# A change to a kernel

A Trainium2 kernel in raw Bass. Each change is traced through the code before it is run; then its result is given, and at the end why.

## The inputs

From the reference program:

~~~python
D_MODEL = 1024
BATCH = 1
SEQ = 256
DEPTH = 2
HEAD_DIM = 64
N_HEADS = 4
BRANCH_WIDTH = N_HEADS * HEAD_DIM
N_BRANCHES = 4
Q_BLOCK = 128
RMS_EPS = 1e-6
DSW_PATTERNS = ((128, 1), (512, 4), (2048, 16))
MLA_Q_RANK = 192
MLA_KV_RANK = 128
MLA_NOPE_DIM = 64
MLA_ROPE_DIM = 32
MLA_V_DIM = 64
ROPE_THETA = 10000.0
NSA_CMP_BLOCK = 32
NSA_CMP_STRIDE = 16
NSA_CMP_HIDDEN = 128
NSA_SEL_BLOCK = 64
NSA_TOP_N = 16
NSA_WINDOW = 512
NSA_KV_DIM = 64
NSA_FORCE_SCORE = 1e9
N_ALIBI_HEADS = 8
D_IN = sum(w for _, w in IN_SPLITS)
N_MIXERS = 2
N_ATTN_LAYERS = (DEPTH + 1) // 2
N_RWKV_LAYERS = DEPTH // 2
DA_HEADS = 8
DA_HEAD_DIM = D_MODEL // (2 * DA_HEADS)
DA_QBLOCK = 128
RMS_EPS_2 = 1e-5
RW_HEAD = 64
RW_HEADS = D_MODEL // RW_HEAD
RW_DECAY_LORA = max(32, int(round(1.8 * D_MODEL ** 0.5 / 32)) * 32)
RW_AAA_LORA = max(32, int(round(1.8 * D_MODEL ** 0.5 / 32)) * 32)
RW_MV_LORA = max(32, int(round(1.3 * D_MODEL ** 0.5 / 32)) * 32)
RW_GN_EPS = 64e-5
MOE_GROUPS = 4
def setup_inputs(seed=0):
    out = dict(first_inputs(seed))
    for name, value in second_inputs(seed + 1).items():
        if name != "x":
            out[name + "_2"] = value
    return out
def setup_inputs(seed=0):
    import zlib
    import numpy as np
    out = dict(_drawn_inputs(seed))
    spreads = {}
    factors = {'mla_q_norm': 7.563,
     'mla_kv_norm': 4.418,
     'nsa_b1': 8.0,
     'nsa_b2': 6.786,
     'b_merge': 8.0,
     'attn_subln_g_2': 6.259,
     'rw_w1_2': 8.0,
     'rw_w2_2': 8.0,
     'rw_a0_2': 5.66,
     'rw_k_k_2': 8.0,
     'rw_k_a_2': 7.034,
     'rw_lnx_g_2': 22.492,
     'rw_lnx_b_2': 24.318,
     'moe_rg_b_2': 8.0,
     'moe_re_b_2': 8.0}
    for name, (base, spread) in spreads.items():
        noise = np.random.default_rng([zlib.crc32(name.encode()), seed]).standard_normal(out[name].shape)
        drawn = base * np.exp(spread * noise) if base else spread * noise
        out[name] = __import__('jax').numpy.asarray(drawn.astype(out[name].dtype))
    for name, factor in factors.items():
        out[name] = (out[name] * factor).astype(out[name].dtype)
    return out
~~~

## The kernel

This version passes the check below. Parts that the changes do not touch are left out, as marked.

~~~python
import math
from contextlib import ExitStack
import numpy as np
import concourse.bass as bass
from concourse import mybir
F = mybir.dt.float32
ALU = mybir.AluOpType
ACT = mybir.ActivationFunctionType
AX = mybir.AxisListType.X
ADD, SUB, MUL, MAX, MIN = ALU.add, ALU.subtract, ALU.mult, ALU.max, ALU.min
P = 128
S = 256
D = 1024
NT = 2
KT = 8
# ... lines 16 to 25 left out
ALPHA = 4.0 ** 0.25
# ... lines 27 to 83 left out
class Done:
    def __init__(self, sem):
        self.sem, self.n, self.at, self.known = sem, 0, {}, False
    def one(self, name=None):
        self.n += 1
        if name is not None:
            self.name(name)
        return self.sem, 1
# ... lines 92 to 97 left out
    def name(self, name):
        assert not self.known or self.at[name] == self.n, (name, self.at[name], self.n)
        self.at[name] = self.n
    def __call__(self, name):
        return self.sem, self.at[name] if self.known else 1
    def all(self):
        return self.sem, self.n
class Tally:
# ... lines 106 to 108 left out
    bn_stats = bn_aggr = tensor_reduce = reciprocal = tensor_copy = memset = tensor_tensor_scan = dma_start = take
# ... lines 110 to 122 left out
        self.tiles, self.of = tiles, {}
# ... lines 124 to 146 left out
        k, _, count = self.at.get(name, (0, None, 16))
# ... lines 148 to 164 left out
def wcols(ap, kt, w):
    return ap[:, 0:kt * w].rearrange("p (k n) -> p k n", k=kt)
def memory(nc, T, out, ctx):
# ... lines 168 to 176 left out
    m.ps = Slots([ctx.enter_context(nc.psum_tensor(f"ps{i}", [P, 1024], F))[:, :] for i in range(4)])
# ... lines 178 to 182 left out
    m.rows_landed, m.end_rows_landed, m.stored = sem("rows_landed"), sem("end_rows_landed"), sem("stored")
# ... lines 184 to 186 left out
    m.hT = sb("hT", 2 * D).rearrange("p (k s) -> p k s", k=KT)
# ... lines 188 to 205 left out
    m.idn = tab["idn"]
    m.vec = sb("vec", T["vecs"].shape[1])
    m.row = sb("row", T["rows"].shape[1])
    m.rw36 = sb("rw36", 2 * KT * 36)
    m.lnr = sb("lnr", 2 * D).rearrange("p (a d) -> p a d", a=2)
    VO, RO = vec_layout(), row_layout()
    def vcol(name, k=0, parts=slice(0, P)):
        return m.vec[parts, VO[name] + k:VO[name] + k + 1]
    def rrow(name, w, off=0):
        return m.row[:, RO[name] + off:RO[name] + off + w]
    def sml(name, w):
        if name not in m.small_at:
            if m.small_next + w > 256:
                m.small_next = 0
            m.small_at[name] = m.small_next
            m.small_next += w
        o = m.small_at[name]
        return m.small[:, o:o + w]
    m.vcol, m.rrow, m.sml, m.VO = vcol, rrow, sml, VO
# ... lines 225 to 309 left out
    r.st = carve(512).rearrange("p (k n) -> p k n", k=KT)
# ... lines 311 to 317 left out
    r.rT, r.kk, r.aT = (big() for _ in range(3))
# ... lines 319 to 327 left out
def tensor_program(t, m):
    pe, act, dve, pool = m.pe, m.act, m.dve, m.pool
    tab, idn, hT, x = m.tab, m.idn, m.hT, m.x
    ps = m.ps
    ps.restart()
    def mm(lst, name=None):
        for n, (o, l, r, first, last) in enumerate(lst):
            i = t.matmul(o, l, r, start=first, stop=last, skip_group_check=True)
            if n == len(lst) - 1:
                i.then_inc(*pe.one(name))
# ... lines 338 to 345 left out
    def tr(lst, name=None):
        for n, (o, a, e) in enumerate(lst):
            i = t.transpose(o, a, e)
            if n == len(lst) - 1:
                i.then_inc(*pe.one(name))
    def tile(name, *free):
        p, old = ps.take(name, *free)
        for engine, done in old:
            t.wait_ge(*engine(done))
        return p
# ... lines 356 to 362 left out
    def attn(T, score, vals, *ready):
        def scores():
            for i in (1, 0):
                p = tile(f"{T} score{i}", (dve, f"{T} sc{i}"))
                for engine, done in ready:
                    t.wait_ge(*engine(done))
# ... lines 369 to 388 left out
    def first_layer(l):
# ... lines 390 to 470 left out
        t.wait_ge(*dve(L + "b cq normed"))
# ... lines 472 to 540 left out
        for i in (1, 0):
            p = tile(L + f"n tr{i}", (act, L + f"n pt{i}"))
            t.wait_ge(*act(L + f"n exp{i}"))
            tr([(p[:, 0:P], m.Pb[i][:, 0:P], idn)], L + f"n tr{i}")
# ... lines 545 to 569 left out
        for u in range(4):
            o = p[:, u * 256:(u + 1) * 256]
            lst.append((o, tab["upp"], sp[0][:, u * 256:(u + 1) * 256], True, False))
            lst.append((o[:, P:256], tab["one"], sp[1][:, u * P:(u + 1) * P], False, True))
# ... lines 574 to 594 left out
        for i in range(NT):
            p = tile(L + f"out{i}", (dve, L + f"x{i}"))
            ws = [wcols(m.w(L + f"wout{half}"), KT, 512) for half in range(2)]
# ... lines 598 to 609 left out
    def final_norm(i):
        p = tile(f"fn{i}", (act, f"fn{i} out a"), (dve, f"fn{i} out b"))
        t.wait_ge(*dve(f"fn{i} x"))
        tr([(p[:, k * P:(k + 1) * P], x[:, i, k * P:(k + 1) * P], idn) for k in range(KT)], f"fn{i}")
# ... lines 614 to 640 stand in the diff
        def opened(n, first, last, *free):
            if first:
                tile(n, *free)
                ps.held.add(ps.of[n])
# ... lines 645 to 648 left out
        def proj_qk(name, half, *cs):
            n = f"da {name}{half}"
            p = opened(n, cs[0] == 0, cs[-1] == 3, (act, n))
            mm(proj_T(wcols(m.w(n), KT, 512), hT, KT, [(p[:, c * 256:(c + 1) * 256], slice(c * P, (c + 1) * P)) for c in cs]),
               n if cs[-1] == 3 else None)
        def proj_v(half, i, ks=range(KT)):
            n = f"da v{half}"
            done = i == 1 and ks[-1] == KT - 1
            p = opened(n, i == 0 and ks[0] == 0, done, (act, n))
            t.wait_ge(*act(f"fn{i} out a"))
            t.wait_ge(*dve(f"fn{i} out b"))
            mm([(p[:, i * 512:(i + 1) * 512], hT[:, k, i * P:(i + 1) * P], wcols(m.w(n), KT, 512)[:, k, :], k == 0, k == KT - 1)
                for k in ks], n if done else None)
# ... lines 662 to 668 left out
        def turned(g, i):
            n = f"da{g}{i} "
            a = (d.Sb, d.S2)[g % 2][i][:, 0:2 * P * (i + 1)]
            p = tile(n + "tr", (act, n + "pt"))
            t.wait_ge(*dve(n + "a"))
            tr([(p[:, c * P:(c + 1) * P], a[:, c * P:(c + 1) * P], idn) for c in range(2 * (i + 1))], n + "tr")
# ... lines 675 to 685 left out
        def oT(i, half):
            name = f"da oT{i}{half}"
            p = tile(name, (act, name + " out a"), (dve, name + " out b"))
            t.wait_ge(*dve(f"da o{i}{half} normed"))
            tr([(p[:, (k // 2 * 4 + k % 2) * P:(k // 2 * 4 + k % 2 + 1) * P], d.o[:, i, (4 * half + k) * P:(4 * half + k + 1) * P], idn)
                for k in range(4)], name)
        def out(i, half, halves=range(2)):
            product("da", d.oT, i, range(4 * half, 4 * half + 4), act(f"da oT{i}{half} out a"), dve(f"da oT{i}{half} out b"), halves=halves)
# ... lines 694 to 744 left out
    def moe(l):
# ... lines 746 to 775 left out
        def before_first(pr):
# ... lines 777 to 779 left out
            else:
                t.wait_ge(*act(N + "all in"))
# ... lines 782 to 785 left out
        def several(pr, before, R):
# ... lines 787 to 807 left out
            t.wait_ge(*act(N + "all in"))
# ... lines 809 to 846 left out
            for i, buf in enumerate((psum[1], psum[0])):
                for r in range(R):
                    if i == 0:
                        t.wait_ge(*(dve(N + W + "yb1") if r == 1 else act(N + W + "yb0" if r < R - 2 else N1 + "all in")))
# ... lines 851 to 859 left out
        def any_number(pr, before):
# ... lines 861 to 864 left out
            t.wait_ge(*dve(N + "all in"))
            t.wait_ge(*act(N + "all in"))
            for w in wg:
                t.wait_ge(*m.w.landed(w))
            for a in range(2):
                bufs = (psum[0], psum[1]) if a else (pg, pt)
                lst = [(dst[:, n * 256:(n + 1) * 256], gv[k // 2][:, k % 2, a * D + c * 512 + n * P:a * D + c * 512 + (n + 1) * P],
                        hT[:, k, :], k == 0, k == KT - 1)
# ... lines 873 to 882 left out
            for a in range(2):
                h3 = e.hid[a].rearrange("p (k s) -> p k s", k=4)
                if a:
                    t.wait_ge(*act(N1 + "all in"))
# ... lines 887 to 896 left out
            t.wait_ge(*dve(N1 + "all in"))
        def up_to_cap(pr, before):
            N, N0, N1 = M + f"{pr} ", M + f"{pr - 1} ", M + f"{pr + 1} "
            wg, wd = [N + f"gu{q}" for q in range(4)], [N + f"dn{q}" for q in range(2)]
            dv = [wcols(m.w(w), 2, 2 * D) for w in wd]
# ... lines 902 to 905 left out
            t.wait_ge(*dve(N + "all in"))
            t.wait_ge(*act(N + "s gu"))
            tr([(psum[0][:, k * P:(k + 1) * P], e.gu[:, k * P:(k + 1) * P], idn) for k in range(4)], N + "s guT")
            next_four(pr, pt, N + "s ")
            t.wait_ge(*dve(N + "s hs"))
            for q in range(2):
                t.wait_ge(*m.w.landed(wd[q]))
                mm_to([(psum[0][64 * n + 32 * a:64 * n + 32 * a + 32, 512:1024], e.hs[:, 2 * q + kk, a, :],
                        dv[q][:, kk, a * D + n * 512:a * D + (n + 1) * 512], q + kk == 0, q + kk == 2)
                       for kk in range(2) for n in range(2) for a in range(2)], before + 26 + 6 * q, N + f"dn{q}")
            t.wait_ge(*act(N1 + "all in"))
# ... lines 917 to 924 left out
        def rare(pr, before, origin):
            N = M + f"{pr} "
            with t.bass.body(N + "rare", parent=origin, valid_engines=[t.engine]):
# ... lines 928 to 937 left out
                with t.bass.body(N + "more", valid_engines=[t.engine]):
# ... lines 939 to 942 left out
                        several(pr, before, 3)
                        t.br(N + "over").branch_hint(back)
                    with t.bass.body(N + "any", valid_engines=[t.engine]):
                        back = t.mark_branch_hint_location()
# ... lines 947 to 952 stand in the diff
        gates_T(psum[1][:, 0:512], M + "first gatesT")
        starts = []
        for pr in range(E // 2):
# ... lines 956 to 972 left out
        mm([((pg, pt)[a][:, 512 * n:512 * n + 512], tab["one"][32 * a:32 * a + 1, :], e.ends[a][:, 512 * n:512 * n + 512], True, True)
            for a in range(2) for n in range(2)], M + "end rows")
        ps.restart()
        ps.free = [((dve, M + "end"), (act, M + "experts"))] * 4
# ... lines 977 to 983 left out
    def rwkv():
# ... lines 985 to 987 left out
        for i in range(NT):
            t.wait_ge(*dve(f"moe0 ln{i}"))
            for half, p in enumerate(ins):
                tr([(p[:, (k % 4) * 256 + i * P:(k % 4) * 256 + i * P + P], x[:, i, k * P:(k + 1) * P], idn)
                    for k in range(4 * half, 4 * half + 4)], f"rw in{half}" if i else None)
        def proj(name, ready, src, halves=range(2)):
            for half in halves:
# ... lines 995 to 998 left out
                mm(proj_T(wcols(m.w(n), KT, 512), src, KT, [(p[:, c * 256:(c + 1) * 256], slice(c * P, (c + 1) * P)) for c in range(4)]), n)
        p = tile("rw k0", (act, "rw k0"))
        t.wait_ge(*m.w.landed("rw k0"))
        w = wcols(m.w("rw k0"), KT, 512)
# ... lines 1003 to 1007 left out
        lv = wcols(m.w("rw lora1"), KT, 288)
# ... lines 1009 to 1014 left out
        mm([o for k in range(KT) for o in ((p[0:64, 0:256], lv[:, k, 0:64], r.xb[:, k, :], k == 0, k == 7),
                                           (p[64:128, 512:768], lv[:, k, 64:128], r.xc[:, k, :], k == 0, k == 7))], "rw wa")
        for half in range(2):
# ... lines 1018 to 1036 left out
        ln = r.xx[:, 0:2, :]
        for n0 in range(0, 4, 2):
            p = tile(f"rw kk{n0}", (dve, f"rw kk{n0} out"))
            t.wait_ge(*dve("rw ln"))
# ... lines 1041 to 1051 left out
        t.wait_ge(*dve("rw rk"))
# ... lines 1053 to 1087 left out
        t.wait_ge(*dve("rw kk out"))
# ... lines 1089 to 1120 left out
        for i in range(NT):
            t.wait_ge(*act(f"rw{i} mv out"))
# ... lines 1123 to 1187 left out
        def oT(i, half):
            name = f"rw oT{i}{half}"
            p = tile(name, (act, name + " out"))
            t.wait_ge(*dve(f"rw o{i}{half} normed"))
# ... lines 1192 to 1233 left out
def vector_program(v, m):
    pe, act, dve, pool = m.pe, m.act, m.dve, m.pool
    tab, x, ps, sml, vcol, rrow = m.tab, m.x, m.ps, m.sml, m.vcol, m.rrow
    def after_own():
        if dve.n:
            v.wait_ge(*dve.all())
    def tt(o, a, b, op, name=None):
        after_own()
        v.tensor_tensor(o, a, b, op).then_inc(*dve.one(name))
    def ts(o, a, s1, s2, op0, op1, name=None):
        after_own()
        if op1 is None:
            v.tensor_scalar(o, a, s1, None, op0).then_inc(*dve.one(name))
        else:
            v.tensor_scalar(o, a, s1, s2, op0, op1).then_inc(*dve.one(name))
    def stt(o, a, s, b, op0, op1, name=None):
        after_own()
        v.scalar_tensor_tensor(out=o, in0=a, scalar=s, in1=b, op0=op0, op1=op1).then_inc(*dve.one(name))
    def red(o, a, op, name=None):
        after_own()
        v.tensor_reduce(o, a, AX, op).then_inc(*dve.one(name))
    def rec(o, a, name=None):
        after_own()
        v.reciprocal(o, a).then_inc(*dve.one(name))
    def cp(o, a, name=None):
        after_own()
        v.tensor_copy(o, a).then_inc(*dve.one(name))
    def ms(o, val, name=None):
        after_own()
        v.memset(o, val).then_inc(*dve.one(name))
    def spread(n, a, name):
        st, mv = sml(f"{n} st", 12), sml(f"{n} mv", 2)
        for half in range(2):
            after_own()
            v.bn_stats(st[:, 6 * half:6 * half + 6], a[:, 512 * half:512 * half + 512]).then_inc(*dve.one())
        after_own()
        v.bn_aggr(mv, st).then_inc(*dve.one())
        ts(mv[:, 1:2], mv[:, 1:2], 1e-5, None, ADD, None, name)
        return mv
# ... lines 1273 to 1323 left out
    def first_layer(l):
# ... lines 1325 to 1441 left out
        ts(f.kcd, p[:, 0:32], vcol("nb2", l), None, ADD, None)
        ms(f.vcb, 0.0)
        for u in range(4):
            r = slice(32 * u, 32 * u + 32)
# ... lines 1446 to 1465 left out
        for s in range(2):
# ... lines 1467 to 1469 left out
            stt(lg[s], zb[s], -1.0, zb[s], MUL, MAX, L + f"d abs{s}")
        tt(o4, o4, bc(gg[2], [P, 8, 64]), MUL)
        tt(y8, y8, o4, ADD)
        for s in range(2):
            w = S - s * P
            v.wait_ge(*act(L + f"d ln{s}"))
            stt(sp[s], zb[s], 0.0, lg[s], MAX, ADD)
            tt(zb[s], zb[s], sp[s], SUB)
            sp4 = sp[s].rearrange("p (u n) -> p u n", u=4)
            tt(sp4, sp4, bc(tab[f"st{s}"].unsqueeze(1), [P, 4, w]), MUL, L + "d sp" if s else None)
# ... lines 1480 to 1483 left out
        tt(zb[0], zb[0], ps(L + "d sum0"), SUB, L + "d s0")
        v.wait_ge(*pe(L + "d sum1"))
        tt(zb[1], zb[1], ps(L + "d sum1")[:, 0:512], SUB, L + "d s1")
        v.wait_ge(*act(L + "d exp"))
        for s in range(2):
            w = S - s * P
            l4 = lg[s].rearrange("p (u n) -> p u n", u=4)
            tt(l4, l4, bc(tab[f"st{s}"].unsqueeze(1), [P, 4, w]), MUL, L + "d a" if s else None)
# ... lines 1492 to 1498 left out
    def final_norm(i):
        n = f"fn{i}"
        ss = sml(n, 1)
# ... lines 1502 to 1505 left out
        v.wait_ge(*act(n + " rms"))
        rec(ss, ss)
        v.wait_ge(m.rows_landed, 16)
# ... lines 1509 to 1530 stand in the diff
        v.wait_ge(*pe(f"{n} oT{i}"))
        cp(dst[:, 4:8, i * P:(i + 1) * P], ps(f"{n} oT{i}")[:, 512:1024].rearrange("p (k s) -> p k s", k=4), f"{n} oT{i} out b")
    def diff_attention():
        d = m.diff
        lam = sml("da lam", 4)
# ... lines 1536 to 1541 left out
        tt(lam[:, 2:3], lam[:, 1:2], lam[:, 0:1], SUB)
        ts(d.lneg, lam[:, 2:3], 0.2, None, SUB, None)
        ts(d.sub, vcol("subln"), 0.8, None, MUL, None, "da sub")
        units = [(g, i) for g in range(4) for i in (1, 0)]
        def front(g, i):
            n = f"da{g}{i}"
            if g > 1:
                v.wait_ge(*pe(f"da{g - 2}{i} tr"))
# ... lines 1550 to 1560 left out
        def squares(i, half):
            o4, h4, ss = heads(i, half, d.o), heads(i, half, m.hb), sml(f"da o{i}{half}", 4)
# ... lines 1563 to 1566 left out
        def normed(i, half):
            o4, ss = heads(i, half, d.o), sml(f"da o{i}{half}", 4)
            v.wait_ge(*act(f"da o{i}{half} rms"))
            rec(ss, ss)
            tt(o4, o4, bc(ss.unsqueeze(2), [P, 4, 128]), MUL, f"da o{i}{half} normed")
# ... lines 1572 to 1581 left out
        normed(1, 0)
# ... lines 1583 to 1585 left out
        normed(0, 0)
# ... lines 1587 to 1590 left out
        oT_half(0, 0)
        back(*units[6])
        back(*units[7])
        for i in (1, 0):
# ... lines 1595 to 1601 stand in the diff
        mx, ix, m1, m2 = (a[:, i:i + 1] for a in (e.mx, e.ix, e.m1, e.m2))
        gl, el = lo[:, 0:4], lo[:, 4:36]
        def first_of(dst, val, rising, top):
            stt(eq, val, top, rising, ALU.is_ge, MUL)
            red(ix, eq, MAX)
            ts(dst, eq, ix, None, ALU.is_equal, None)
        v.wait_ge(*pe(M + f"route{i}"))
        tt(lo, ps(M + f"route{i}")[:, 0:36], rrow("mb", 36, 36 * l), ADD, M + f"logits{i}")
        red(mx, gl, MAX)
        g4, oh = eq[:, 0:4], e.g_oh[:, i]
        stt(g4, gl, mx, tab["rog"], ALU.is_ge, MUL)
# ... lines 1613 to 1617 left out
        stt(e2, e.k1[:, i], 2 * NEG, em, MUL, ADD)
# ... lines 1619 to 1621 left out
    def gate_in(l):
        e, M = m.moe, f"moe{l} "
        tt(e.ex[:, :, 0:4], e.lo[:, :, 0:4], bc(e.mx.unsqueeze(2), [P, 2, 4]), SUB)
        tt(e.m2, e.m2, e.m1, SUB, M + "gates in")
    def gates_of(l):
        e, M = m.moe, f"moe{l} "
# ... lines 1628 to 1632 left out
        rec(e.gp, e.gp)
        ts(e.m1, e.m2, 1.0, None, ADD, None)
        rec(e.m1, e.m1)
# ... lines 1636 to 1640 left out
    def moe(l):
        e, M = m.moe, f"moe{l} "
        acc, pos, gates, psum = e.acc, e.pos, e.gates, ps.tiles
# ... lines 1644 to 1648 left out
        def places(four, name=None):
            if four < E // 4:
                e4 = slice(4 * four, 4 * four + 4)
                tt(oh4, bc(pos[:, :, e4].unsqueeze(3), [P, 2, 4, CAP]), bc(io.unsqueeze(1).unsqueeze(1), [P, 2, 4, CAP]), ALU.is_equal)
# ... lines 1653 to 1658 stand in the diff
                    for h in range(2):
                        tt(og5[:, :, h], oh4[:, :, 2 * q:2 * q + 2, :], bc(gates[:, :, e2].unsqueeze(3), [P, 2, 2, CAP]), MUL,
                           name if q and h else None)
        def next_four(pr, buf, way):
# ... lines 1663 to 1670 left out
        def behind_oh():
            cnt, cnt2 = sml(M + "cnt", 16), sml(M + "cnt2", 16)
# ... lines 1673 to 1684 left out
        def based(pr):
            if pr == E // 2 - 1:
                for i in range(NT):
                    stt(acc[:, i, :], x[:, i, :], ALPHA, acc[:, i, :], MUL, ADD)
        def added(i, before, pr):
            if i:
                return dve.to(before + 32, M + f"{pr + 1} all in")
            return dve.to(before + 30, M + "acc0") if pr == E // 2 - 1 else dve.one()
        def several(pr, before, R):
# ... lines 1694 to 1697 left out
            e2 = slice(2 * pr, 2 * pr + 2)
# ... lines 1699 to 1708 left out
            src = (psum[0][:, 512:1024], psum[1][:, 0:512], psum[1][:, 512:1024])
            for r, (sg, hs) in enumerate(((e.sg, e.hs), *zip(e.sg2, e.hs2))[:R]):
                g5 = src[r].rearrange("p (k a c n) -> p k a c n", k=4, a=2, c=2)
# ... lines 1712 to 1722 left out
            after_own()
            v.tensor_tensor(acc[:, 0, :], acc[:, 0, :], psum[1], ADD).then_inc(*added(0, before, pr))
            v.wait_ge(*pe(N + "out"))
            after_own()
# ... lines 1727 to 1789 left out
        mv = spread(f"{M} 1", acc[:, 1, :], f"{M} var1")
# ... lines 1791 to 1794 left out
        v.wait_ge(*pe(M + "end rows"))
# ... lines 1796 to 1800 left out
        for half in range(2):
# ... lines 1802 to 1806 left out
    def rwkv():
        r = m.rw
        hT, xx, kT, kk, aT, Lc, lw, rT = m.hT, r.xx, r.kT, r.kk, r.aT, r.Lc, r.lw, r.rT
# ... lines 1810 to 1830 left out
        v.wait_ge(*act("rw kk"))
# ... lines 1832 to 1837 left out
        for k in range(KT):
            after_own()
            v.tensor_tensor_scan(Lc[:, k, :], tab["rst"], lw[:, k, :], 0.0, MUL, ADD).then_inc(*dve.one())
        tt(flat(lw), flat(Lc), flat(lw), SUB, "rw decay")
        ln = xx[:, 0:2, :]
        v.wait_ge(*pe("rw norm"))
        ts(ln, two(ps("rw norm"), 256), 1e-24, None, MAX, None, "rw norm")
        v.wait_ge(*act("rw ln"))
        rec(ln, ln, "rw ln")
        kk4 = kk.rearrange("p (h n) s -> p n h s", h=2)
        for n0 in range(0, 4, 2):
            v.wait_ge(*pe(f"rw kk{n0}"))
# ... lines 1850 to 1893 left out
        for i in range(NT):
            masked(i, "rk", ("rk", "mle"))
# ... lines 1896 to 1906 left out
        def norm(i, half, parts=(0, 1)):
            cols, heads = slice(512 * half, 512 * half + 512), slice(8 * half, 8 * half + 8)
# ... lines 1909 to 1913 left out
            if 0 in parts:
                red(mu, h8, ADD)
                ts(mu, mu, 1.0 / 64, None, MUL, None)
                tt(h8, h8, wide(mu), SUB)
# ... lines 1918 to 1923 left out
            rec(va, va)
# ... lines 1925 to 1927 left out
            tt(y, y, r.add[i][:, cols], ADD, n + " normed")
        def decayed(c, src):
            tt(r.S[c + 1].rearrange("p (k n) -> p k n", k=KT), src.rearrange("p (k n) -> p k n", k=KT),
# ... lines 1931 to 1941 left out
        def seen(i, rows):
            y4 = m.hb[rows, i, :].rearrange("p (k a n) -> p a k n", k=KT, a=2)
            v.wait_ge(*pe(f"rw{i} y1"))
            v.wait_ge(*act(f"rw{i} y0"))
            tt(y4, y4, ps(f"rw{i} y1")[rows].rearrange("p (a k n) -> p a k n", a=2, k=KT), ADD, f"rw{i} y1")
# ... lines 1947 to 1950 left out
        seen(0, slice(64, P))
# ... lines 1952 to 1954 left out
        reads(1)
        state(2)
        norm(0, 0, (1,))
        seen(1, slice(0, P))
# ... lines 1959 to 1965 stand in the diff
    moe(0)
    rwkv()
    moe(1)
def scalar_program(s, m):
    pe, act, dve = m.pe, m.act, m.dve
    T, tab, x, ps, sml, vcol = m.T, m.tab, m.x, m.ps, m.sml, m.vcol
    def after_own():
        if act.n:
            s.wait_ge(*act.all())
    def fn(o, a, f, name=None, bias=None, scale=1.0, acc=None):
        after_own()
        k = {"scale": scale}
        if bias is not None:
            k["bias"] = bias
        if acc is not None:
            k["accum_out"] = acc
        s.activation(o, a, f, **k).then_inc(*act.one(name))
    def cp(o, a, name=None):
        after_own()
        s.activation(o, a, ACT.Copy).then_inc(*act.one(name))
    def norm_in(l, i):
        n = f"norm{l}{i}"
        ss = sml(n, 1)
# ... lines 1989 to 1998 left out
        for k in range(4):
            fn(m.hT[:, k, i * P:(i + 1) * P], p[:, k * P:(k + 1) * P], ACT.Copy, n + " out a" if k == 3 else None,
               scale=vcol("norm_g", 8 * l + k))
    def exps(n, T, Sb, Pb, SL):
        mx, sm = sml(f"{T} mx{n}", 4), sml(f"{T} sm{n}", 4)
        s.wait_ge(*dve(f"{T} mx{n}"))
        for u in range(4):
            fn(Pb[:, u * SL:(u + 1) * SL], Sb[:, u * SL:(u + 1) * SL], ACT.Exp, f"{T} exp{n}" if u == 3 else None,
               bias=mx[:, u:u + 1], acc=sm[:, u:u + 1])
    def tile_out(name, dst, i):
        s.wait_ge(*pe(name))
        cp(dst[:, 0:4, i * P:(i + 1) * P], ps(name)[:, 0:512].rearrange("p (k s) -> p k s", k=4), name + " out a")
    def first_layer(l):
        f, L, gates = m.first, f"l{l} ", []
        tmp = f.tmp
        def sigmoid_of(n, done, c0=0, t0=0):
            s.wait_ge(*pe(L + n))
            s.wait_ge(*dve(done))
            fn(tmp[:, t0:t0 + 512].rearrange("p (t n) -> p t n", t=NT), two(ps(L + n), c0 + 256)[:, :, c0:c0 + 256], ACT.Sigmoid,
               L + (n if n.endswith("gate") else n[0] + " gate") + " sigmoid")
        def fill(n=2):
            for _ in range(n):
# ... lines 2021 to 2024 left out
                for c in range(2):
                    k = 2 * (g % 2) + c
                    fn(f.sgates[b][:, 1024 * half + k * 256:1024 * half + (k + 1) * 256], ps(n_)[:, c * 256:(c + 1) * 256], ACT.Sigmoid,
                       n_ + " out" if c else None, bias=vcol("bm", 32 * l + 8 * b + 4 * half + k))
# ... lines 2029 to 2032 left out
        def powers(T, was):
            for i in (1, 0):
                if was:
                    s.wait_ge(*pe(f"{was} tr{i}"))
                exps(str(i), T, m.Sb[i], m.Pb[i], P * (i + 1))
        def turned(T):
            for i in (1, 0):
                s.wait_ge(*pe(f"{T} tr{i}"))
# ... lines 2041 to 2053 left out
        cq, ss = f.cq, sml(L + "b ss", 4)
# ... lines 2055 to 2073 left out
        for half in range(2):
# ... lines 2075 to 2078 left out
        fn(f.cg, ps(L + "c v").rearrange("p (t n) -> p t n", t=NT)[:, :, 128:140], ACT.Exp, L + "c g", scale=-1.0)
# ... lines 2080 to 2084 left out
        fn(g2, g1, ACT.Exp, L + "c gelu", scale=-2.0 * 0.7978845608028654)
# ... lines 2086 to 2090 left out
        for i in (1, 0):
            s.wait_ge(*pe(L + f"s tr{i}"))
            exps(str(i), L + "n", m.Sb[i], m.Pb[i], 32)
        heads_out("d q", ((f.qT, "d qT"),))
        for i in (1, 0):
            s.wait_ge(*pe(L + f"n tr{i}"))
            cp(m.PTb[i][:, 0:P], ps(L + f"n tr{i}")[:, 0:P], L + f"n pt{i}")
# ... lines 2098 to 2103 left out
        for i in range(2):
            s.wait_ge(*dve(L + f"d abs{i}"))
            fn(lg[i], lg[i], ACT.Exp, scale=-1.0)
        for i in range(2):
            fn(lg[i], lg[i], ACT.Ln, L + f"d ln{i}", bias=1.0)
# ... lines 2109 to 2118 left out
    def final_norm(i):
        n, ss = f"fn{i}", sml(f"fn{i}", 1)
# ... lines 2121 to 2123 left out
        fn(ss, ss, ACT.Sqrt, n + " rms")
        tile_out(n, m.hT, i)
    def layer_norm(n, tiles):
        for i in tiles:
# ... lines 2128 to 2138 stand in the diff
        d, lam = m.diff, sml("da lam", 4)
        s.wait_ge(*dve("l1 merged1"))
        rows(0)
        for i in range(NT):
            final_norm(i)
        s.wait_ge(*dve("fn1 x"))
        rows(1)
# ... lines 2146 to 2160 left out
        def turned(g, i):
            n = f"da{g}{i} "
            s.wait_ge(*pe(n + "tr"))
            cp(d.PTb[i][:, 0:2 * P * (i + 1)], ps(n + "tr")[:, 0:2 * P * (i + 1)], n + "pt")
# ... lines 2165 to 2168 left out
        def rms(i, half):
            ss = sml(f"da o{i}{half}", 4)
            s.wait_ge(*dve(f"da o{i}{half} ms"))
            fn(ss, ss, ACT.Sqrt, f"da o{i}{half} rms")
        def oT_half(i, half):
            n = f"da oT{i}{half}"
            s.wait_ge(*pe(n))
            fn(d.oT[:, 4 * half:4 * half + 2, i * P:(i + 1) * P], ps(n)[:, 0:256].rearrange("p (k s) -> p k s", k=2), ACT.Copy,
               n + " out a", scale=d.sub)
# ... lines 2178 to 2209 left out
        values(*units[6])
        turned(*units[7])
        rms(1, 1)
        values(*units[7])
# ... lines 2214 to 2220 stand in the diff
        g4 = e.ex[:, :, 0:4]
        s.wait_ge(*dve(M + "gates in"))
        fn(g4, g4, ACT.Exp)
        fn(e.m2, e.m2, ACT.Exp, M + "gates exp")
# ... lines 2225 to 2229 left out
        def last(o, a, count, name):
            after_own()
            s.activation(o, a, ACT.Copy).then_inc(*act.to(count, name))
        def several(pr, before, R):
# ... lines 2234 to 2244 left out
            src = (psum[0][:, 512:1024], psum[1][:, 0:512], psum[1][:, 512:1024])
            for r, sg in enumerate((e.sg, *e.sg2)[:R]):
                g5 = src[r].rearrange("p (k a c n) -> p k a c n", k=4, a=2, c=2)
# ... lines 2248 to 2254 left out
            if R > 2:
                cp(e.yb, pg[:, 0:512], N + W + "yb0")
                s.wait_ge(*pe(N + "dn1"))
                last(e.yb2[1], psum[0][:, 0:512], before + 15, N1 + "all in")
            else:
                last(e.yb, pg[:, 0:512], before + 15, N1 + "all in")
# ... lines 2261 to 2264 left out
        act.name(M + "0 all in")
        for pr in range(E // 2):
# ... lines 2267 to 2271 left out
            with s.If(many != 0):
                most = s.value_load(e.flag2[0:1, pr:pr + 1], min_val=0, max_val=1)
                with s.If(most != 0):
                    for a in range(2):
                        bufs = (psum[0], psum[1]) if a else (pg, pt)
                        s.wait_ge(*pe(N + ("gu3" if a else "f gu0")))
                        s.wait_ge(*dve(N + "f hid0" if a else N + "all in"))
                        fn(e.hid[a], bufs[0], ACT.Sigmoid, N + f"f sig{a}")
                    next_four(pr, pg, N + "f ")
                    last(e.pad[0:1], tab["one"][0:1, 0:1], before + 15, N1 + "all in")
# ... lines 2282 to 2297 left out
            if pr == E // 2 - 3:
                for a, row in enumerate(e.ends):
                    s.dma_start(row, T["erows"][l, a:a + 1]).then_inc(m.end_rows_landed, 16)
        act.name(M + "experts")
        fn(e.pad[0:1], tab["one"][0:1, 0:1], ACT.Sqrt)
        ss, mv, y = sml(f"{M} ss0", 2), sml(f"{M} 1 mv", 2), e.acc[:, 0, :]
# ... lines 2304 to 2316 left out
    def rwkv():
# ... lines 2318 to 2331 left out
        fn(sml("rw tiny", 1)[0:1], m.tab["one"][0:1, 0:1], ACT.Sigmoid)
        for half in range(2):
            for n_, dst, bias in (("lw", r.lw, "w0"), ("aT", r.aT, "a0")):
                n = f"rw {n_}{half}"
                s.wait_ge(*pe(n))
                for c in range(4):
                    fn(dst[:, 4 * half + c, :], ps(n)[:, c * 256:(c + 1) * 256], ACT.Sigmoid, n if c == 3 else None,
                       bias=vcol(bias, 4 * half + c))
        for k in range(KT):
            fn(r.kk[:, k, :], r.kT[:, k, :], ACT.Copy, "rw kk" if k == KT - 1 else None, scale=vcol("kk", k))
        proj_out("r", r.rT)
        ln, sg = r.xx[:, 0:2, :], r.xx[:, 2:4, :]
        s.wait_ge(*dve("rw norm"))
        fn(ln, ln, ACT.Sqrt, "rw ln")
# ... lines 2346 to 2352 left out
        fn(flat(r.vt), flat(r.Lc), ACT.Exp, "rw e1", scale=dec)
        fn(flat(r.xb), flat(r.Lc), ACT.Exp, "rw e3", scale=-dec)
        fn(flat(r.lw), flat(r.lw), ACT.Exp, "rw e2", scale=dec)
# ... lines 2356 to 2359 left out
        for half in range(2):
# ... lines 2361 to 2373 left out
        for i in range(NT):
            out(i, "mv", B[i]["mv"])
# ... lines 2376 to 2387 left out
        for i in range(NT):
# ... lines 2389 to 2391 left out
            if i:
                fn(r.mu[1][0:1, 0:1], tab["one"][0:1, 0:1], ACT.Sqrt)
            out(i, "y0", m.hb[:, i, :], "")
        s.wait_ge(*m.pool("rw o1 ready"))
        rows(2)
# ... lines 2397 to 2400 left out
        def oT_half(i, half):
            n = f"rw oT{i}{half}"
            s.wait_ge(*pe(n))
            cp(r.oT[:, 4 * half:4 * half + 4, i * P:(i + 1) * P], ps(n)[:, 0:512].rearrange("p (k s) -> p k s", k=4), n + " out")
# ... lines 2405 to 2411 stand in the diff
    fn(sml("tiny", 1)[0:1], m.mT[0:1, 0, 0:1], ACT.Sqrt)
    for l in range(L1):
        first_layer(l)
    diff_attention()
    moe(0)
    rwkv()
    moe(1)
    for done, i, c in (("ln0", 0, slice(0, D)), ("ln1a", 1, slice(0, 512)), ("ln1", 1, slice(512, D))):
        s.wait_ge(*dve("moe1 " + done))
        s.dma_start(m.out[0, i * P:(i + 1) * P, c], x[:, i, c]).then_inc(m.stored, 16)
    s.wait_ge(m.stored, 48)
def gpsimd_program(g, m):
    pe, act, dve, pool = m.pe, m.act, m.dve, m.pool
    g.memset(m.mT[:, 0:2, :], 0.0).then_inc(*pool.one("zeros"))
    g.wait_ge(m.consts_landed, 32)
    for l in range(L1):
# ... lines 2428 to 2430 left out
        g.memset(m.first.blk.rearrange("p q a n -> p (q a n)"), 0.0).then_inc(*pool.one(L + "blk zero"))
    for l in range(2):
        M = f"moe{l} "
        n = "da" if l == 0 else "rw"
        g.wait_ge(*pe(n + " end"))
# ... lines 2436 to 2441 stand in the diff
                g.wait_ge(*dve(f"rw{i} n"))
                g.wait_ge(*pool.all())
                g.tensor_tensor(u3(d["Y"]), u3(d["n"]), bc(m.tab["i64"].unsqueeze(1), [P, 16, 64]), ADD).then_inc(*pool.one(f"rw{i} Y"))
            r = m.rw
            g.wait_ge(*dve("rw bonT"))
            g.wait_ge(*act("rw v1"))
            g.wait_ge(m.rows_landed, 16 * 3)
            g.wait_ge(*pe("rw1 ktok"))
            for i in range(NT):
                c, c3 = r.add[i], r.add[i].rearrange("p (h n) -> p h n", h=16)
                for o, a, b, op, name in ((c3, r.vt[:, i, :].rearrange("p (h n) -> p h n", h=16), bc(r.bon[:, i, :].unsqueeze(2), [P, 16, 64]), MUL, None),
                                          (c, c, m.lnr[:, 1, :], ADD, None), (c, c, r.gt[:, i, :], MUL, None),
                                          (r.gt[:, i, :], r.gt[:, i, :], m.lnr[:, 0, :], MUL, f"rw o{i} ready")):
                    g.wait_ge(*pool.all())
                    g.tensor_tensor(o, a, b, op).then_inc(*pool.one(name))
def sync_program(y, m):
    T, pe, act, dve = m.T, m.pe, m.act, m.dve
    ring, count, free = list(m.ring) + m.moe.lent + m.extra, [0] * (RING + MORE + SPARE), [None] * (RING + MORE + SPARE)
    order = list(range(RING))
    def slot(name, freed):
        k = order.pop(0)
        order.append(k)
        if free[k] is not None:
            for engine, done in free[k]:
                y.wait_ge(*engine(done))
# ... lines 2467 to 2475 left out
    def pieces(name, freed, *parts):
        k = slot(name, freed)
        for dst, src in parts:
            count[k] += 1
            y.dma_start(dst(ring[k]), src).then_inc(m.w.sems[k], 16)
        landing(k, name)
    def first_tables():
        n = 0
        for dst, src in ((m.row, T["rows"]), (m.tfirst, T["tfirst"]), (m.tab["cz0"], T["cz0"]), (m.tab["cz1"], T["cz1"]),
                         (m.rw36, T["wr"])):
            y.dma_start(dst, src).then_inc(m.first_landed, 16)
# ... lines 2487 to 2530 left out
        for half in range(2):
# ... lines 2532 to 2535 left out
    for half in range(2):
        cols(f"da wo{half}", T["attn_w_o_2"][0], 512 * half, 512, "da out0")
    def experts(l, ready, late=()):
        M = f"moe{l} "
# ... lines 2540 to 2554 left out
    for half in range(2):
# ... lines 2556 to 2559 left out
    for half in range(2):
        cols(f"rw r{half}", wr[0], 512 * half, 512, f"rw r{half}")
    for half in range(2):
# ... lines 2563 to 2570 left out
    for q, step in enumerate(("rw1 ak", "rw1 mv", "rw1 rb", "rw1 rk")):
# ... lines 2572 to 2578 left out
def program(nc, T, out):
    with ExitStack() as ctx:
# ... lines 2581 to 2583 left out
        for _ in range(2):
            for one in programs:
                one(Tally(), m)
                for done in m.engines:
                    done.n = 0
        for done in m.engines:
            done.known = True
# ... lines 2591 to 2600 left out
        @block.tensor
        def _(eng):
            tensor_program(eng, m)
        @block.vector
# ... lines 2605 to 2611 stand in the diff
    for n, w in _VECS:
        out[n] = o
        o += w
    return out
# ... lines 2616 to 2631 left out
def layout(i):
    def colmaj(a):
        return np.ascontiguousarray(a.reshape(-1, P).T)
    tabs = tables()
    qn = np.zeros((L1, 256), np.float32)
    qn[:, :192] = i["mla_q_norm"]
    v = {
        "norm_g": colmaj(i["norm_g"]), "qn": colmaj(qn), "kvn": colmaj(i["mla_kv_norm"]), "nb1": colmaj(i["nsa_b1"]),
# ... lines 2640 to 2646 stand in the diff
        "mb": np.concatenate([i["moe_rg_b_2"], i["moe_re_b_2"]], axis=1).reshape(-1), "nb2v": i["nsa_b2"][:, 1].reshape(-1),
    }
    vecs = np.concatenate([v[n] for n, _ in _VECS], axis=1)
    rows = np.tile(np.concatenate([r[n] for n, _ in _ROWS])[None], (P, 1))
    pairs = [(i["final_norm_g"], i["final_norm_g"])]
    pairs += [(i["ln1_g_2"][0], i["ln1_b_2"][0]), (i["ln1_g_2"][1], i["ln1_b_2"][1]), (i["rw_lnx_g_2"][0], i["rw_lnx_b_2"][0])]
    lrows = np.stack([np.tile(np.stack(p)[None], (P, 1, 1)) for p in pairs])
    common = [k for k in tabs if k not in FIRST_TABLES and k[0:2] != "cz"]
    arrays = {
        "x": i["x"], "vecs": vecs, "rows": rows, "lrows": lrows, "erows": np.stack([i["ln2_g_2"], i["ln2_b_2"]], axis=1),
# ... lines 2657 to 2690 left out
~~~

## The check

Each version is built for the chip and then run in the instruction-level simulator with its race detector on. The run must end, and the outputs must be finite and agree with the reference within bounds. A version can fail by a data race, a semaphore race, a deadlock, NaN or inf, wrong values, a read of memory that it has not written, or a refusal by the build. The simulator fills memory that was never written with NaN and refuses most reads of bytes that still belong to an earlier tile. The race detector takes semaphore waits and drains, with what follows from them, as order. Queue order serves between TensorE's matmuls and transposes, except in the row-tile case below; on another engine it does not order a compute instruction's write after an earlier compute instruction's read, whatever the distance. It also counts as data races, when nothing orders them, two engines on one PSUM bank and 32-partition quadrant, reads included; two matmuls from different row tiles of one tiling mode into one bank and quadrant; and two Pool instructions in which different Q7 cores both read or both write the same 16 partitions, the cores being counted from each operand's start partition. A wait on an engine's compute instruction covers its earlier compute instructions. Most reads of SBUF or PSUM bytes last written under another tensor's name are refused, padding included.

## Change 1, to the kernel above

~~~diff
--- before.py
+++ after.py
@@ -614,27 +614,33 @@
     def product(n, srcT, i, ks, *ready, halves=range(2)):
         name = f"{n} out{i}"
         if ks[0] == 0 and halves[0] == 0:
-            tile(name, (dve, f"{n} ln{i}"))
+            tile(name, (dve, f"{n} x{i}"))
             ps.held.add(ps.of[name])
             for half in range(2):
                 t.wait_ge(*m.w.landed(f"{n} wo{half}"))
         p = ps(name)
         for done in ready:
             t.wait_ge(*done)
-        mm([(p[:, 512 * half:512 * half + 512], srcT[:, k, i * P:(i + 1) * P], wcols(m.w(f"{n} wo{half}"), KT, 512)[:, k, :],
-             k == 0, k == KT - 1) for half in halves for k in ks], name if ks[-1] == KT - 1 and halves[-1] == 1 else None)
+        for half in halves:
+            done = ks[-1] == KT - 1
+            mm([(p[:, 512 * half:512 * half + 512], srcT[:, k, i * P:(i + 1) * P], wcols(m.w(f"{n} wo{half}"), KT, 512)[:, k, :],
+                 k == 0, k == KT - 1) for k in ks], name + "ab"[half] if done else None)
+            if done and half:
+                pe.name(name)
     def join(n, l, tiles):
         pe.name(f"{n} end")
         for i in tiles:
             ps.held.discard(ps.of[f"{n} out{i}"])
             name = f"{n} xT{i}"
             p = tile(name, (act, name + " out a"), (dve, name + " out b"))
-            t.wait_ge(*dve(f"{n} ln{i}"))
-            tr([(p[:, k * P:(k + 1) * P], x[:, i, k * P:(k + 1) * P], idn) for k in range(KT)], name)
+            for half in range(2):
+                t.wait_ge(*dve(f"{n} normed{i}{half}"))
+                tr([(p[:, k * P:(k + 1) * P], x[:, i, k * P:(k + 1) * P], idn) for k in range(4 * half, 4 * half + 4)], name + "ab"[half])
             p = tile(f"moe{l} route{i}", (dve, f"moe{l} logits{i}"))
-            t.wait_ge(*act(name + " out a"))
-            t.wait_ge(*dve(name + " out b"))
-            mm([(p[:, 0:36], hT[:, k, i * P:(i + 1) * P], m.rw36[:, 36 * (KT * l + k):36 * (KT * l + k + 1)], k == 0, k == KT - 1) for k in range(KT)], f"moe{l} route{i}")
+            for half in range(2):
+                t.wait_ge(*(dve(name + " out b") if half else act(name + " out a")))
+                mm([(p[:, 0:36], hT[:, k, i * P:(i + 1) * P], m.rw36[:, 36 * (KT * l + k):36 * (KT * l + k + 1)], k == 0, k == KT - 1)
+                    for k in range(4 * half, 4 * half + 4)], f"moe{l} route{i}" if half else None)
     def diff_attention():
         d = m.diff
         units = [(g, i) for g in range(4) for i in (1, 0)]
@@ -947,6 +953,8 @@
                         any_number(pr, before)
                         t.br(N + "over").branch_hint(back)
         t.wait_ge(*dve(M + "0 oh"))
+        for i in range(NT):
+            t.wait_ge(*pool(f"{('da', 'rw')[l]} ln{i}"))
         for half in range(2):
             gather(psum[0][:, 512 * half:512 * half + 512], half, M + f"first gather{half}")
         t.wait_ge(*dve(M + "0 places"))
@@ -1509,22 +1517,28 @@
         stt(x[:, i, :], x[:, i, :], ss, m.lnr[:, 0, :], MUL, MUL, n + " x")
         v.wait_ge(*pe(n))
         cp(m.hT[:, 4:8, i * P:(i + 1) * P], ps(n)[:, 512:1024].rearrange("p (k s) -> p k s", k=4), n + " out b")
-    def layer_norm(n, src, rows, tiles, name):
-        for i in tiles:
-            stt(x[:, i, :], x[:, i, :], ALPHA, src(i), MUL, ADD, f"{n} x{i}")
-            mv = spread(f"{n}{i}", x[:, i, :], f"{n} var{i}")
-            v.wait_ge(*act(f"{n} std{i}"))
-            rec(mv[:, 1:2], mv[:, 1:2])
-            v.wait_ge(m.rows_landed, 16 * (rows + 1))
-            stt(x[:, i, :], x[:, i, :], mv[:, 0:1], m.lnr[:, 0, :], SUB, MUL)
-            stt(x[:, i, :], x[:, i, :], mv[:, 1:2], m.lnr[:, 1, :], MUL, ADD, name(i))
-    def join(n, l, rows, tiles):
+    def join(n, l, tiles):
         dve.name(f"{n} end")
         for i in tiles:
-            v.wait_ge(*pe(f"{n} out{i}"))
-            layer_norm(f"{n}{i}", lambda _: ps(f"{n} out{i}"), rows, (i,), lambda i: f"{n} ln{i}")
-            v.wait_ge(*pe(f"{n} xT{i}"))
-            cp(m.hT[:, 4:8, i * P:(i + 1) * P], ps(f"{n} xT{i}")[:, 512:1024].rearrange("p (k s) -> p k s", k=4), f"{n} xT{i} out b")
+            st, mv, p = sml(f"{n}{i} st", 12), sml(f"{n}{i} mv", 2), ps(f"{n} out{i}")
+            for half in range(2):
+                c = slice(512 * half, 512 * half + 512)
+                v.wait_ge(*pe(f"{n} out{i}" + "ab"[half]))
+                stt(x[:, i, c], x[:, i, c], ALPHA, p[:, c], MUL, ADD, f"{n} x{i}" if half else None)
+                after_own()
+                v.bn_stats(st[:, 6 * half:6 * half + 6], x[:, i, c]).then_inc(*dve.one())
+            after_own()
+            v.bn_aggr(mv, st).then_inc(*dve.one())
+            ts(mv[:, 1:2], mv[:, 1:2], 1e-5, None, ADD, None, f"{n}{i} var{i}")
+            v.wait_ge(*act(f"{n}{i} std{i}"))
+            rec(mv[:, 1:2], mv[:, 1:2])
+            for half in range(2):
+                c = slice(512 * half, 512 * half + 512)
+                ts(x[:, i, c], x[:, i, c], mv[:, 0:1], mv[:, 1:2], SUB, MUL, f"{n} normed{i}{half}")
+            v.wait_ge(*pe(f"{n} xT{i}b"))
+            for k in range(4, KT):
+                ts(m.hT[:, k, i * P:(i + 1) * P], ps(f"{n} xT{i}")[:, k * P:(k + 1) * P], vcol("ln1g", 8 * l + k), vcol("ln1b", 8 * l + k),
+                   MUL, ADD, f"{n} xT{i} out b" if k == KT - 1 else None)
         for i in tiles:
             route(l, i)
     def oT_out(n, dst, i):
@@ -1595,7 +1609,7 @@
             squares(i, 1)
             normed(i, 1)
             oT_half(i, 1)
-        join("da", 0, 1, (1, 0))
+        join("da", 0, (1, 0))
     def route(l, i):
         e, M = m.moe, f"moe{l} "
         lo, eq, em, e2 = e.lo[:, i], e.eq[:, i], e.em[:, i], e.e2[:, i]
@@ -1653,6 +1667,7 @@
                 if four == 0:
                     dve.name(M + "0 oh")
                     behind_oh()
+                    v.wait_ge(*pool(f"{('da', 'rw')[l]} ln{0 if l == 0 else 1}"))
                 for q in range(2):
                     og5 = e.og[q].rearrange("p (t h e n) -> p t h e n", t=NT, h=2, e=2)
                     e2 = slice(4 * four + 2 * q, 4 * four + 2 * q + 2)
@@ -1959,7 +1974,7 @@
         norm(0, 1)
         for half in range(2):
             norm(1, half)
-        join("rw", 1, 3, range(NT))
+        join("rw", 1, range(NT))
     for l in range(L1):
         first_layer(l)
     diff_attention()
@@ -2128,11 +2143,14 @@
             mv = sml(f"{n}{i} mv", 2)
             s.wait_ge(*dve(f"{n} var{i}"))
             fn(mv[:, 1:2], mv[:, 1:2], ACT.Sqrt, f"{n} std{i}")
-    def join(n, tiles):
+    def join(n, l, tiles):
         act.name(f"{n} end")
         for i in tiles:
             layer_norm(f"{n}{i}", (i,))
-            tile_out(f"{n} xT{i}", m.hT, i)
+            s.wait_ge(*pe(f"{n} xT{i}a"))
+            for k in range(4):
+                fn(m.hT[:, k, i * P:(i + 1) * P], ps(f"{n} xT{i}")[:, k * P:(k + 1) * P], ACT.Identity,
+                   f"{n} xT{i} out a" if k == 3 else None, bias=vcol("ln1b", 8 * l + k), scale=vcol("ln1g", 8 * l + k))
     def rows(i):
         s.dma_start(m.lnr, T["lrows"][i]).then_inc(m.rows_landed, 16)
     def diff_attention():
@@ -2214,7 +2232,7 @@
         oT_half(1, 1)
         rms(0, 1)
         oT_half(0, 1)
-        join("da", (1, 0))
+        join("da", 0, (1, 0))
     def moe(l):
         e, M = m.moe, f"moe{l} "
         psum = ps.tiles
@@ -2405,7 +2423,7 @@
         for i, half in ((0, 0), (0, 1), (1, 0), (1, 1)):
             rms(i, half)
             oT_half(i, half)
-        join("rw", range(NT))
+        join("rw", 1, range(NT))
     s.dma_start(x[:, 0], T["x"][0, 0:P]).then_inc(m.x_landed[0], 16)
     s.dma_start(m.tcom, T["tcom"]).then_inc(m.consts_landed, 16)
     s.wait_ge(*m.pool("zeros"))
@@ -2436,6 +2454,13 @@
         g.wait_ge(*act(n + " end"))
         g.wait_ge(*dve(n + " end"))
         g.memset(m.moe.acc, 0.0).then_inc(*pool.one(M + "acc zero"))
+        g.wait_ge(m.rows_landed, 16 * (2 if l == 0 else 4))
+        for i in ((1, 0), (0, 1))[l]:
+            xi = m.x[:, i, :]
+            g.wait_ge(*pe(f"{n} xT{i}b"))
+            for row, op, name in ((0, MUL, None), (1, ADD, f"{n} ln{i}")):
+                g.wait_ge(*pool.all())
+                g.tensor_tensor(xi, xi, m.lnr[:, row, :], op).then_inc(*pool.one(name))
         if l == 0:
             for i in range(NT):
                 d = blocks(m)[i]
@@ -2605,7 +2630,7 @@
         def _(eng):
             vector_program(eng, m)
 _VECS = (("norm_g", 16), ("qn", 4), ("kvn", 2), ("nb1", 4), ("nb2", 2), ("bm", 64), ("mu", 48), ("w0", 8), ("a0", 8),
-         ("kk", 8), ("ka", 8), ("rk", 8), ("subln", 1))
+         ("kk", 8), ("ka", 8), ("rk", 8), ("subln", 1), ("ln1g", 16), ("ln1b", 16))
 _ROWS = (("lam", 256), ("mb", 72), ("nb2v", 128))
 def vec_layout():
     o, out = 0, {}
@@ -2640,7 +2665,7 @@
         "nb2": colmaj(np.concatenate([i["nsa_b2"][:, 0], i["nsa_b2"][:, 0]], axis=1)), "bm": colmaj(i["b_merge"]),
         "mu": colmaj(i["rw_mu_2"]), "w0": colmaj(i["rw_w0_2"]), "a0": colmaj(i["rw_a0_2"]), "kk": colmaj(i["rw_k_k_2"]),
         "ka": colmaj(i["rw_k_a_2"]), "rk": colmaj(i["rw_r_k_2"]),
-        "subln": colmaj(i["attn_subln_g_2"]),
+        "subln": colmaj(i["attn_subln_g_2"]), "ln1g": colmaj(i["ln1_g_2"]), "ln1b": colmaj(i["ln1_b_2"]),
     }
     r = {
         "lam": i["attn_lambda_2"].reshape(-1),
~~~

### Trace

1. The hunks in order.
 - TensorE `product`: the PSUM tile of `{n} out{i}` is now released by dve `{n} x{i}`. There is one `mm` per half, with pe names `…a` and `…b`, and `{n} out{i}` stays as an alias.
 - TensorE `join`: transposes and routing matmuls are split by half, on dve `{n} normed{i}{half}` and pe `{n} xT{i}a/b`.
 - TensorE `moe`: waits on pool `ln0` and `ln1` before the first gather.
 - VectorE: `layer_norm` is removed. `join` computes the statistics inline, writes normalised x, and applies gain and bias while copying to `hT[:, 4:8]`.
 - VectorE: `join` calls lose `rows`, and `places` gains a pool wait.
 - ScalarE: `join` gets `l` and writes `hT[:, 0:4]` by Identity with scale and bias columns.
 - Pool: waits on `rows_landed`, then multiplies and adds `m.lnr` onto x.
 - Tables: `ln1g` and `ln1b`, 16 columns each, are added to `vecs`.

2. `product`: can VectorE read a half while TensorE still writes its bank? A PSUM tile is 1024 fp32, two 2 KiB banks. Half 0 writes columns 0–511 and half 1 writes 512–1023. For da, ks 0–3 come first with `done` False, then ks 4–7 with `done` True; half 0 ends `da out1a` and half 1 ends `da out1b`. VectorE reads `p[:, c]` only after that half's own name, so the engines are on different banks. `k == 0` starts each bank once. `pe.name(name)` records the count just reached, so the sync program's `"da out0"` still resolves.

3. Tile release: is `{n} x{i}` late enough? It is named on the stt of half 1, the last PSUM read, since `bn_stats` reads x. The stt of half 0 is earlier on the same engine and covered. That closes it.

4. `xT`: ScalarE reads columns 0–511 after `xT{i}a`, while TensorE may write 512–1023 for half 1, which is the other bank. VectorE reads 512–1023 after `xT{i}b`. The routing matmuls k 0–3 wait on act `out a`, and k 4–7 on dve `out b`. The group starts at k = 0 and ends at k = 7 in one bank, with no other matmul between.

5. Gain and bias columns: `colmaj` of a [2, 1024] array gives [128, 16], and column 8l+k holds element 128k+p of layer l, which matches the transposed chunk k. For l = 1, k = 7 the index is 15, inside 16. Both tables come last in `_VECS`, so older offsets stand. VectorE takes two [P, 1] scalars of equal dtype, fp32. ScalarE's scale and bias may be per-partition operands, as the Trainium skill's ScalarE page allows. The growth is 128 bytes per partition.

6. Pool on x: can it overwrite x before the transposes have read it? It waits `pe({n} xT{i}b)`, which covers half a too. VectorE's write `normed{i}1` precedes that through TensorE's wait. MUL and ADD are separated by `g.wait_ge(*pool.all())`. Operands start at partition 0, so each core keeps its own 16 partitions, and everything is in SBUF. For `lnr`, layer 0 waits 32 after `rows(1)`. Layer 1 waits 64, after `rows(2)`, itself issued after pool `rw o1 ready`; that stands earlier on Pool, so there is no cycle. The issue of the third `rows` is left out, so its order behind Pool's reads of `lnr` cannot be read here.

7. Later readers of x: the gathers wait pool `ln0` and `ln1`. VectorE waits `ln0` for l = 0 (order 1, 0) and `ln1` for l = 1 (order 0, 1), the last one each time, before `based` reads x. Pool needs only pe `xT{i}b`, earlier act and dve points, and the rows, so no engine waits in a circle.

8. Statistics on VectorE: `bn_stats` per half, `bn_aggr`, then eps, then name `{n}{i} var{i}`. With n = "da", i = 1 the name is `da1 var1`. ScalarE's `layer_norm("da1", (1,))` waits `f"{n} var{i}"` = `da1 var1` and signals `da1 std1`, and VectorE waits `f"{n}{i} std{i}"` = `da1 std1`. The semaphore names agree.

9. Do the buffers agree as well? VectorE now takes `mv = sml(f"{n}{i} mv", 2)` with n = "da", i = 1, which is `da1 mv`. ScalarE's unchanged line is also `mv = sml(f"{n}{i} mv", 2)`, but its n is already `"da1"`, because `join` calls `layer_norm(f"{n}{i}", (i,))`. Its key is `da11 mv`. The removed VectorE code also passed `f"{n}{i}"` as n, and `spread(f"{n}{i}", …)` gave `da11 mv`, which matched. `sml` allots by name: a new name takes a new offset in `m.small`. So the two engines now hold different columns. The same holds for the other tiles: `da0 mv` against `da00 mv`, `rw0 mv` against `rw00 mv`, `rw1 mv` against `rw11 mv`.

10. Consequence on VectorE: `mv[:, 1:2]` holds var + 1e-5. ScalarE's Sqrt works in place on another column. VectorE passes the `std` wait and executes `rec(mv[:, 1:2], mv[:, 1:2])`, giving 1/(var + eps). Then `ts(…, mv[:, 0:1], mv[:, 1:2], SUB, MUL)` forms (x − mean)/(var + eps) instead of (x − mean)/std. This is wrong by a factor of std, and feeds `hT`, routing, the experts and the residual in both layers.

11. What does ScalarE's Sqrt read in `da11 mv`? No printed line on VectorE now writes under that name. `sml` wraps at 256 columns, so the offset either falls on columns that another name has used, or on columns nothing wrote. The first case reads a stale finite value, possibly negative, whose root goes to a column nobody needs or damages one. The second is a read of unwritten memory. The list of names is partly left out. The printed names are many: `st` at 12 plus `mv` at 2 for each norm of `join`, `cnt` and `cnt2` at 16 each per layer, and `mx` and `sm` at 4 per attention tile. A wrap therefore looks likely, and with it written columns.

12. Could the stray access be a race? VectorE waits `std{i}` directly after `var{i}`, and ScalarE waits `var{i}` first, so the Sqrt lies ordered between VectorE's earlier and later accesses to `m.small`. A race is not shown.

13. Weighing: banks, names of waits, table columns and Pool's order hold. The mismatch of `da1 mv` and `da11 mv` is certain on every schedule, and the square root never reaches the reciprocal. The forecast is finite but wrong outputs. A read of unwritten `m.small` columns, met earlier at ScalarE's Sqrt, is the main alternative, and NaN from a negative stale value is a lesser one.

Verdict before the run: it gives wrong values (chance of passing: 3 in 100).

### Result

The version was refused by the build.

~~~text
AssertionError: Valid range for Sqrt on the Scalar Engine is [0.0, 3.32306998946229e35], got -1.547951
~~~

## Trying a fix

Step 9 found this fault. The refused Sqrt input, -1.547951, fits step 11's stale value: ScalarE roots `da11 mv`, while VectorE writes `da1 mv`. VectorE's `join` must again use ScalarE's key. Forming it there mends both layers and leaves the agreeing semaphore names alone.

~~~diff
--- before.py
+++ after.py
@@ -1521,5 +1521,5 @@
         dve.name(f"{n} end")
         for i in tiles:
-            st, mv, p = sml(f"{n}{i} st", 12), sml(f"{n}{i} mv", 2), ps(f"{n} out{i}")
+            st, mv, p = sml(f"{n}{i}{i} st", 12), sml(f"{n}{i}{i} mv", 2), ps(f"{n} out{i}")
             for half in range(2):
                 c = slice(512 * half, 512 * half + 512)
~~~

Both engines now take `da11 mv`, `da00 mv`, `rw00 mv` and `rw11 mv`, so Sqrt reads variance plus 1e-5 and the reciprocal reads its root. The `st` and `mv` keys and widths are those of the passing kernel, so the allotment in `m.small` adds no columns. The remaining risk is a hidden fault around Pool's use of `m.lnr`, since the third `rows` issue is left out. A pass is likely. Chance of passing: 84 in 100.

The patched version passed the check.

The pass confirms that with one name on both engines the refused Sqrt is gone, and that no further fault the check looks for shows; the patched version was not run on a chip. The patch cures the fault for the check, adds no wait and gives up nothing of the change. The renamed `mv` is what matters; the renamed `st`, which VectorE alone uses, was not tested apart. Passing ScalarE's helper a separate scratch name would serve as well.

## Why change 1 failed

The deciding rule is in the kernel's code: `sml` returns columns by name alone, so two engines are sure of the same scratch columns only where their names expand to the same string. Before the change the removed VectorE `layer_norm` called `spread(f"{n}{i}", ...)` with n already carrying the index, so it doubled the index as ScalarE's helper still does. The range that Sqrt accepts comes from the message alone.

The build refuses this version, so no program exists and nothing reaches a chip.

The trace in hindsight. Step 13 went wrong: it ranked finite wrong outputs first and "NaN from a negative stale value is a lesser one". It weighed the misplaced square root by its missing result, "the square root never reaches the reciprocal", rather than by the operand it takes. VectorE executes `v.wait_ge(*act(f"{n}{i} std{i}"))` before `rec(mv[:, 1:2], mv[:, 1:2])`, so for each tile the Sqrt on the foreign column runs before the wrong reciprocal exists, and whatever it meets there is met first.

Step 11 had the needed possibility, "a stale finite value, possibly negative", but did not ask whether a negative input to Sqrt is itself refused. The exact value could not be worked out on the page, since it depends on the partly unprinted order of `sml` names.

The patched version passes, so no second fault that the check finds was hidden. The order of the third `rows` behind Pool's reads of `lnr`, left open in step 6, raised no complaint in that run.

To carry over. When a helper that builds scratch names from its argument is inlined on one engine, expand the name by hand on both engines, index by index, since matching semaphore names say nothing about matching columns. Then rank the consequences by which instruction reads the wrong column first, and ask whether its function accepts any value there.
